# Filler matmuls on the tensor engine around the RMS-norm reduction and root-spreading steps, to hold its clock

A Trainium2 kernel in raw Bass, reviewed for correctness before it was run.

## The reference

~~~python
import math
import jax, jax.numpy as jnp
from jax import lax
import numpy as np
D_MODEL = 1024
BATCH = 1
SEQ = 1024
DEPTH = 2
DEC_BATCH = 8
DEC_SEQ = 4
PAST_LEN = 4096
PAGE_SIZE = 128
HEAD_DIM = 64
N_HEADS_A = 8
N_HEADS_B = 8
N_KV_B = 2
GQA_GROUP = N_HEADS_B // N_KV_B
DILATED_GROUPS = ((128, 1), (512, 4), (2048, 16))
WIN_A = max(w for w, _ in DILATED_GROUPS)
WIN_B = 128
BLOCK = 128
ROT_DIM = HEAD_DIM // 4
ROPE_THETA = 500000.0
EPS = 1e-6
SCALE = HEAD_DIM ** -0.5
W_A = N_HEADS_A * HEAD_DIM
W_B = N_HEADS_B * HEAD_DIM
W_KVB = N_KV_B * HEAD_DIM
MIX_WIDTH = W_A + W_B
IN_COLS = 3 * W_A + W_B + 2 * W_KVB
SPLITS = (W_A, 2 * W_A, 3 * W_A, 3 * W_A + W_B, 3 * W_A + W_B + W_KVB)
D_FF = -(-8 * D_MODEL // (3 * 256)) * 256
kernel_name = "hymba_dilated_swa_sink_decoder_step"
def rms_norm(x, g):
    xf = x.astype(jnp.float32)
    y = xf * lax.rsqrt(jnp.mean(xf * xf, axis=-1, keepdims=True) + EPS)
    return (y * g.astype(jnp.float32)).astype(x.dtype)
def rope_partial(x, pos):
    half = ROT_DIM // 2
    inv = jnp.exp(-math.log(ROPE_THETA) * jnp.arange(0, ROT_DIM, 2, dtype=jnp.float32) / ROT_DIM)
    ang = pos.astype(jnp.float32)[:, None] * inv[None, :]
    cos = jnp.cos(ang)[:, None, :]
    sin = jnp.sin(ang)[:, None, :]
    xr = x[..., :ROT_DIM].astype(jnp.float32)
    x1, x2 = xr[..., :half], xr[..., half:]
    rot = jnp.concatenate([x1 * cos - x2 * sin, x2 * cos + x1 * sin], axis=-1).astype(x.dtype)
    return jnp.concatenate([rot, x[..., ROT_DIM:]], axis=-1)
def mix_inputs(x, g_attn, w_in, qn_a, kn_a, qn_b, kn_b, pos):
    n, l, _ = x.shape
    h = rms_norm(x, g_attn)
    proj = jnp.einsum('nld,de->nle', h, w_in)
    qa, ka, va, qb, kb, vb = jnp.split(proj, SPLITS, axis=-1)
    heads = lambda z, nh: z.reshape(n, l, nh, HEAD_DIM)
    qa = rope_partial(rms_norm(heads(qa, N_HEADS_A), qn_a), pos)
    ka = rope_partial(rms_norm(heads(ka, N_HEADS_A), kn_a), pos)
    qb = rope_partial(rms_norm(heads(qb, N_HEADS_B), qn_b), pos)
    kb = rope_partial(rms_norm(heads(kb, N_KV_B), kn_b), pos)
    return qa, ka, heads(va, N_HEADS_A), qb, kb, heads(vb, N_KV_B)
def softmax_parts(s, sink):
    m = jnp.max(s, axis=-1, keepdims=True)
    if sink is not None:
        m = jnp.maximum(m, sink)
    p = jnp.exp(s - m)
    den = jnp.sum(p, axis=-1, keepdims=True)
    if sink is not None:
        den = den + jnp.exp(sink - m)
    return p, m, den
def banded_attention(q, k, v, max_dist, sink):
    n, l, h, hd = q.shape
    hk = k.shape[2]
    g = h // hk
    lp = -(-l // BLOCK) * BLOCK
    pad = ((0, 0), (0, lp - l), (0, 0), (0, 0))
    q, k, v = (jnp.pad(z, pad) for z in (q, k, v))
    nb = lp // BLOCK
    qb = q.reshape(n, nb, BLOCK, hk, g, hd)
    def with_prev(z):
        zb = z.reshape(n, nb, BLOCK, hk, hd)
        prev = jnp.concatenate([jnp.zeros_like(zb[:, :1]), zb[:, :-1]], axis=1)
        return jnp.concatenate([prev, zb], axis=2)
    k2, v2 = with_prev(k), with_prev(v)
    s = jnp.einsum('nbihgd,nbjhd->nbhgij', qb, k2, preferred_element_type=jnp.float32) * SCALE
    i = jnp.arange(BLOCK)[:, None]
    j = jnp.arange(2 * BLOCK)[None, :]
    dist = i + BLOCK - j
    first = (jnp.arange(nb) == 0)[:, None, None]
    valid = (dist >= 0) & (dist <= max_dist) & ~(first & (j < BLOCK))
    s = jnp.where(valid[None, :, None, None], s, -jnp.inf)
    p, m, den = softmax_parts(s, sink)
    o = jnp.einsum('nbhgij,nbjhd->nbhgid', p, v2.astype(jnp.float32)) / den
    o = o.transpose(0, 1, 4, 2, 3, 5).reshape(n, lp, h, hd)[:, :l]
    lse = (m + jnp.log(den))[..., 0].transpose(0, 1, 4, 2, 3).reshape(n, lp, h)[:, :l]
    return o, lse
def combine_dilations(outs, lses):
    w = jax.nn.softmax(jnp.stack(lses, axis=0), axis=0)
    return jnp.sum(w[..., None] * jnp.stack(outs, axis=0), axis=0)
def dilated_attention_prompt(q, k, v):
    n, s, h, hd = q.shape
    outs, lses = [], []
    for w, d in DILATED_GROUPS:
        lsub = -(-(-(-s // d)) // BLOCK) * BLOCK
        sp = lsub * d
        def split(z):
            z = jnp.pad(z, ((0, 0), (0, sp - s), (0, 0), (0, 0)))
            return z.reshape(n, lsub, d, h, hd).transpose(0, 2, 1, 3, 4).reshape(n * d, lsub, h, hd)
        o, lse = banded_attention(split(q), split(k), split(v), w // d, None)
        outs.append(o.reshape(n, d, lsub, h, hd).transpose(0, 2, 1, 3, 4).reshape(n, sp, h, hd)[:, :s])
        lses.append(lse.reshape(n, d, lsub, h).transpose(0, 2, 1, 3).reshape(n, sp, h)[:, :s])
    return combine_dilations(outs, lses)
def dilated_attention_sample(q, k_all, v_all):
    n, t, h, hd = q.shape
    l = k_all.shape[1] - t
    outs, lses = [], []
    for w, d in DILATED_GROUPS:
        taps = jnp.arange(w // d + 1) * d
        idx = (l + jnp.arange(t))[:, None] - taps[None, :]
        valid = idx >= 0
        idc = jnp.clip(idx, 0)
        kg = jnp.take(k_all, idc, axis=1)
        vg = jnp.take(v_all, idc, axis=1)
        s = jnp.einsum('nthd,ntjhd->nhtj', q, kg, preferred_element_type=jnp.float32) * SCALE
        s = jnp.where(valid[None, None], s, -jnp.inf)
        p, m, den = softmax_parts(s, None)
        o = jnp.einsum('nhtj,ntjhd->nthd', p, vg.astype(jnp.float32)) / den.transpose(0, 2, 1, 3)
        outs.append(o)
        lses.append((m + jnp.log(den))[..., 0].transpose(0, 2, 1))
    return combine_dilations(outs, lses)
def window_attention_sample(q, k_all, v_all, sink):
    n, t, h, hd = q.shape
    hk = k_all.shape[2]
    l = k_all.shape[1] - t
    qg = q.reshape(n, t, hk, h // hk, hd)
    s = jnp.einsum('nthgd,njhd->nhgtj', qg, k_all, preferred_element_type=jnp.float32) * SCALE
    qpos = PAST_LEN + jnp.arange(t)
    kpos = PAST_LEN - l + jnp.arange(l + t)
    dist = qpos[:, None] - kpos[None, :]
    valid = (dist >= 0) & (dist < WIN_B) & (kpos >= 0)[None, :]
    s = jnp.where(valid, s, -jnp.inf)
    p, m, den = softmax_parts(s, sink)
    o = jnp.einsum('nhgtj,njhd->nthgd', p, v_all.astype(jnp.float32)) / den.transpose(0, 3, 1, 2, 4)
    return o.reshape(n, t, h, hd)
def mix_output_and_ffn(x, oa, ob, on_a, on_b, w_out, g_ffn, w_gate_up, w_down):
    n, l, _ = x.shape
    oa = rms_norm(oa.reshape(n, l, W_A), on_a)
    ob = rms_norm(ob.reshape(n, l, W_B), on_b)
    mix = jnp.concatenate([oa, ob], axis=-1).astype(x.dtype)
    x = x + jnp.einsum('nle,ed->nld', mix, w_out)
    h = rms_norm(x, g_ffn)
    gate, up = jnp.split(jnp.einsum('nld,df->nlf', h, w_gate_up), 2, axis=-1)
    return x + jnp.einsum('nlf,fd->nld', jax.nn.silu(gate) * up, w_down)
def setup_inputs(seed: int = 0) -> dict:
    key = jax.random.key(seed)
    ks = jax.random.split(key, 18)
    f32 = jnp.float32
    la = min(WIN_A, PAST_LEN)
    lb = min(WIN_B, PAST_LEN)
    nrm = lambda k, shape, scale=1.0: scale * jax.random.normal(k, shape, f32)
    gain = lambda k, shape: 1.0 + 0.02 * jax.random.normal(k, shape, f32)
    return {
        "x_prompt": nrm(ks[0], (BATCH, SEQ, D_MODEL)),
        "x_sample": nrm(ks[1], (DEC_BATCH, DEC_SEQ, D_MODEL)),
        "cache_a": nrm(ks[2], (DEPTH, DEC_BATCH, la, 2, N_HEADS_A, HEAD_DIM)),
        "cache_b": nrm(ks[3], (DEPTH, DEC_BATCH, lb, 2, N_KV_B, HEAD_DIM)),
        "attn_norm": gain(ks[4], (DEPTH, D_MODEL)),
        "w_in": nrm(ks[5], (DEPTH, D_MODEL, IN_COLS), D_MODEL ** -0.5),
        "q_norm_a": gain(ks[6], (DEPTH, HEAD_DIM)),
        "k_norm_a": gain(ks[7], (DEPTH, HEAD_DIM)),
        "q_norm_b": gain(ks[8], (DEPTH, HEAD_DIM)),
        "k_norm_b": gain(ks[9], (DEPTH, HEAD_DIM)),
        "sinks_b": nrm(ks[10], (DEPTH, N_HEADS_B)),
        "out_norm_a": gain(ks[11], (DEPTH, W_A)),
        "out_norm_b": gain(ks[12], (DEPTH, W_B)),
        "w_out": nrm(ks[13], (DEPTH, MIX_WIDTH, D_MODEL), MIX_WIDTH ** -0.5),
        "ffn_norm": gain(ks[14], (DEPTH, D_MODEL)),
        "w_gate_up": nrm(ks[15], (DEPTH, D_MODEL, 2 * D_FF), D_MODEL ** -0.5),
        "w_down": nrm(ks[16], (DEPTH, D_FF, D_MODEL), D_FF ** -0.5),
    }
def reference(x_prompt, x_sample, cache_a, cache_b, attn_norm, w_in, q_norm_a, k_norm_a, q_norm_b,
              k_norm_b, sinks_b, out_norm_a, out_norm_b, w_out, ffn_norm, w_gate_up, w_down):
    s_len = x_prompt.shape[1]
    t_len = x_sample.shape[1]
    pos_p = jnp.arange(s_len, dtype=jnp.int32)
    pos_s = PAST_LEN + jnp.arange(t_len, dtype=jnp.int32)
    la_p = min(WIN_A, s_len)
    lb_p = min(WIN_B, s_len)
    xp, xs = x_prompt, x_sample
    new_a_p, new_b_p, new_a_s, new_b_s = [], [], [], []
    for layer in range(DEPTH):
        pre = (attn_norm[layer], w_in[layer], q_norm_a[layer], k_norm_a[layer],
               q_norm_b[layer], k_norm_b[layer])
        post = (out_norm_a[layer], out_norm_b[layer], w_out[layer], ffn_norm[layer],
                w_gate_up[layer], w_down[layer])
        sink = sinks_b[layer].astype(jnp.float32).reshape(N_KV_B, GQA_GROUP)[:, :, None, None]
        qa, ka, va, qb, kb, vb = mix_inputs(xp, *pre, pos_p)
        oa = dilated_attention_prompt(qa, ka, va)
        ob, _ = banded_attention(qb, kb, vb, WIN_B - 1, sink)
        new_a_p.append(jnp.stack([ka[:, s_len - la_p:], va[:, s_len - la_p:]], axis=2))
        new_b_p.append(jnp.stack([kb[:, s_len - lb_p:], vb[:, s_len - lb_p:]], axis=2))
        xp = mix_output_and_ffn(xp, oa, ob, *post)
        qa, ka, va, qb, kb, vb = mix_inputs(xs, *pre, pos_s)
        full_a = jnp.concatenate([cache_a[layer], jnp.stack([ka, va], axis=2).astype(cache_a.dtype)], axis=1)
        full_b = jnp.concatenate([cache_b[layer], jnp.stack([kb, vb], axis=2).astype(cache_b.dtype)], axis=1)
        oa = dilated_attention_sample(qa, full_a[:, :, 0], full_a[:, :, 1])
        ob = window_attention_sample(qb, full_b[:, :, 0], full_b[:, :, 1], sink)
        new_a_s.append(full_a[:, t_len:])
        new_b_s.append(full_b[:, t_len:])
        xs = mix_output_and_ffn(xs, oa, ob, *post)
    return (xp, xs, jnp.stack(new_a_p), jnp.stack(new_b_p), jnp.stack(new_a_s), jnp.stack(new_b_s))
_drawn_inputs = setup_inputs
def setup_inputs(seed=0):
    import zlib
    import numpy as np
    out = dict(_drawn_inputs(seed))
    spreads = {}
    factors = {'q_norm_a': 3.937,
     'k_norm_a': 3.351,
     'q_norm_b': 4.147,
     'k_norm_b': 3.182,
     'sinks_b': 2.727,
     'out_norm_a': 3.779,
     'out_norm_b': 3.805,
     'ffn_norm': 3.801}
    for name, (base, spread) in spreads.items():
        noise = np.random.default_rng([zlib.crc32(name.encode()), seed]).standard_normal(out[name].shape)
        drawn = base * np.exp(spread * noise) if base else spread * noise
        out[name] = __import__('jax').numpy.asarray(drawn.astype(out[name].dtype))
    for name, factor in factors.items():
        out[name] = (out[name] * factor).astype(out[name].dtype)
    return out
~~~

## The kernel before

This version passed the check below.

Parts that the change does not touch are left out, as marked.

~~~python
from contextlib import ExitStack
import math
import numpy as np
import concourse.bass as bass
from concourse import mybir
F32 = mybir.dt.float32
F32R = mybir.dt.float32r
ACT = mybir.ActivationFunctionType
ALU = mybir.AluOpType
AX = mybir.AxisListType
ds = bass.ds
P = 128
D = 1024
DC = D // P
SEQ = 1024
QT = SEQ // P
DEPTH = 2
NB, TS = 8, 4
NS = NB * TS
T = SEQ + NS
NW = 3
W = T // NW
HD = 64
HA, HB, KVB = 8, 8, 2
NP = HA // 2
LA, LB = 2048, 128
PAST = 4096
FF = 2816
FI = FF // (2 * P)
ROT = HD // 4
EPS = 1e-6
SCALE = HD ** -0.5
WA = HA * HD
COL_QA, COL_KA, COL_VA, COL_QB, COL_KB, COL_VB = 0, WA, 2 * WA, 3 * WA, 4 * WA, 4 * WA + KVB * HD
NEG = -1e30
WIN = 512
NFAR = (LA - WIN) // 16
FAR_N = [NFAR + TS, NFAR, NFAR, NFAR]
FAR_AT = [0, NFAR + TS, 2 * NFAR + TS, 3 * NFAR + TS]
NKEYS = WIN + 4 * NFAR + TS
GQA, GKA, GQB, GKB, GATT, GFFN, GOUT = 0, 1, 2, 3, 4, 12, 20
NG = 28
# ... lines 43 to 49 left out
def constants():
# ... lines 51 to 54 left out
    pos = np.concatenate([np.arange(SEQ), np.tile(PAST + np.arange(TS), NB)]).astype(np.float32)
# ... lines 56 to 61 left out
    c["c_cos"] = np.tile(cos, (2, 1)).astype(np.float32)
    c["c_sin"] = np.tile(sin, (2, 1)).astype(np.float32)
# ... lines 64 to 77 left out
    c["c_fold"] = np.tile(np.eye(NS), (4, 1)).astype(np.float32)
    return c
def trunk(nc, x_prompt, x_sample, cache_a, cache_b, attn_norm, w_in, q_norm_a, k_norm_a, q_norm_b,
# ... lines 81 to 84 left out
    x_spill = nc.dram_tensor("x_spill", (P, DC * T), F32).ap()
    with ExitStack() as ctx:
        ctx.enter_context(nc.allow_non_contiguous_dma(reason="small gains are laid on partitions"))
        def tensor(scope, name, shape, dt=F32):
            return scope.enter_context(nc.sbuf_tensor(name, shape, dt))
        def sem(name):
            return ctx.enter_context(nc.semaphore(name))
        class Signal:
            def __init__(self, name, per_layer, starts=0):
                self.sem, self.per_layer, self.starts = sem(name), per_layer, starts
            def at(self, layer, count):
                return layer * self.per_layer + count + self.starts
        ident = tensor(ctx, "ident", [P, P])
        ones = tensor(ctx, "ones", [P, 1])
        blocks = tensor(ctx, "blocks", [P, P])
        cos = tensor(ctx, "cos", [P, T])
        sin = tensor(ctx, "sin", [P, T])
        mask_a = tensor(ctx, "mask_a", [P, SEQ])
        mask_b = tensor(ctx, "mask_b", [P, 2 * P])
        gains_all = tensor(ctx, "gains_all", [P, DEPTH * NG])
# ... lines 105 to 174 left out
        ps = ctx.enter_context(nc.psum_tensor("ps", [P, 8, 512], F32))
# ... lines 176 to 186 left out
        N_GAINS = 8 + 6 * DEPTH
# ... lines 188 to 200 left out
        UNITS = 2 + 4 * NP
        RAW = [16, 32]
        RAW_P = [16, 32, 64, 80]
# ... lines 204 to 207 left out
        K_ROPE, Q_ROPE = 6, 8
        ROPE_P = K_ROPE + 2 * Q_ROPE
# ... lines 210 to 221 left out
        DSTEPS = [(p, m, i) for p in range(NP) for i in range(QT) for m in "ab"]
        ND = len(DSTEPS)
# ... lines 224 to 244 left out
        SPREAD_AFTER = {2: 0, 4: 1, 6: 2}
# ... lines 246 to 261 left out
        USES = use_spread(NP - 1, 3) + 1
# ... lines 263 to 267 left out
        TURNS = 9 + 16 * (NB - 1) + 12 + 4 * (NP - 1)
        START, STOP = 6, ND - 2
# ... lines 270 to 273 left out
        FILL = [upto[s] - (upto[s - 1] if s else 0) for s in range(len(loads))]
# ... lines 275 to 292 left out
        HID = 2 * NW
        DOWN = NW * DC
# ... lines 295 to 301 left out
        MEETS = 2
# ... lines 303 to 314 left out
        NORMS = [(0, DC, 0, D), (0, NP, 8, WA), (NP, NP, 12, WA), (0, DC, 16, D)]
        ADDS = [0, 7, 10, 13]
        def product(pe, out, left, right, n, start=True, stop=True):
            mm = None
            for c in range(n):
# ... lines 320 to 325 left out
        def _(sp):
            for signal in (w_split, rope, o_split, f_split, hid, gated, downed, ffn_added, act_lo, *o_done, *o_added):
                sp.sem_inc(signal.sem, 1)
            def x_load(t):
                src = x_prompt[0, t * P:(t + 1) * P, :] if t < QT else x_sample.rearrange("b t d -> (b t) d")
                sp.dma_start(xy_tile[t][0:rows_of(t), :], src).then_inc(x_tile_in[t], 16)
            sp.dma_start(ident[:], c_ident).then_inc(ident_in, 16)
            for t in range(QT + 1):
                x_load(t)
            for dst, src in ((ones, c_ones), (blocks, c_blocks), (cos, c_cos),
                             (sin, c_sin), (mask_a, c_mask_a), (mask_b, c_mask_b)):
                sp.dma_start(dst[:], src).then_inc(consts_in, 16)
            sp.wait_ge(x_tile_kept, 2 * (QT + 1))
# ... lines 339 to 777 left out
        def _(dve):
# ... lines 779 to 814 left out
            with dve.Fori(0, DEPTH) as l:
# ... lines 816 to 875 left out
                def mask_and_min(d, c):
                    p, m, i = DSTEPS[d]
                    n, a = P * len(key_tiles[d]), 512 * c
                    w = min(512, n - a)
                    mask = mask_a[:, SEQ - n + a:SEQ - n + a + w] if m == "a" else mask_b[:, 2 * P - n:]
                    for hh in range(2):
                        k = chunk_of[d, c, hh]
# ... lines 883 to 942 left out
                    nc.vector.reciprocal(st_s[:, 8:9], st_s[:, 5:6]).then_inc(s_sums.sem, 1)
                    dve.wait_ge(s_sums.sem, s_sums.at(l, 5 * b + 1))
                    nc.vector.reciprocal(st_s[0:NS, 9:10], st_s[0:NS, 6:7]).then_inc(s_sums.sem, 1)
                def scale_a(b):
                    dve.wait_ge(s_sums.sem, s_sums.at(l, 5 * b + 2))
                    nc.vector.tensor_scalar(p_s[:, 0:NKEYS], p_s[:, 0:NKEYS], st_s[:, 8:9], None, ALU.mult
                                            ).then_inc(s_sums.sem, 1)
                def scale_b(b):
                    dve.wait_ge(s_sums.sem, s_sums.at(l, 5 * b + 3))
                    nc.vector.tensor_scalar(p_s[0:NS, NKEYS:], p_s[0:NS, NKEYS:], st_s[0:NS, 9:10], None, ALU.mult
                                            ).then_inc(s_sums.sem, 1)
                def add_sinks(p):
                    dve.wait_ge(sink_exped.sem, sink_exped.at(l, 2 * p + 2))
                    window = sum_p[:, 32 * p:32 * p + 32].rearrange("p (i m h) -> p m h i", m=2, h=2)[:, 1]
                    nc.vector.tensor_tensor(window, window, sink_p[:], ALU.add).then_inc(sums_ready.sem, 1)
                    dve.wait_ge(sums_ready.sem, sums_ready.at(l, 2 * p + 1))
                    nc.vector.reciprocal(inv_p[:], sum_p[:, 32 * p:32 * p + 32]).then_inc(sums_ready.sem, 1)
                def spread(p):
                    dve.wait_ge(mix_kept.sem, mix_kept.at(l, 16 * p + 16))
                    for q in range(4):
                        n = use_spread(p, q)
                        part = xm[:, p + NP * (q // 2), 512 * (q % 2):512 * (q % 2 + 1)]
                        nc.vector.tensor_tensor(part, part, ps[:, sample_bank(n), :], ALU.mult
                                                ).then_inc(s_read[n % 2].sem, 1)
                        yield
                def sample():
                    dve.wait_ge(masks_in.sem, masks_in.at(l, 64))
                    nc.vector.tensor_tensor(p_s[0:NS, 0:HB], sinks[0:NS, :], pick[:], ALU.mult).then_inc(sink_s.sem, 1)
                    dve.wait_ge(sink_s.sem, sink_s.at(l, 1))
                    nc.vector.reduce_sum(st_s[0:NS, 10:11], p_s[0:NS, 0:HB], AX.X).then_inc(sink_s.sem, 1)
                    dve.wait_ge(sink_s.sem, sink_s.at(l, 2))
                    nc.vector.tensor_scalar(st_s[0:NS, 11:12], st_s[0:NS, 10:11], -1.0, None, ALU.mult
                                            ).then_inc(sink_s.sem, 1)
                    dve.wait_ge(sink_s.sem, sink_s.at(l, 3))
                    dve.sem_inc(waits_alone, 1)
                    for pr in range(NP):
                        yield
                        keep_far(0, pr)
                        yield
                    n = use_last(0)
                    nc.vector.tensor_copy(kt_t[:], ps[:, sample_bank(n), 0:P]).then_inc(s_read[n % 2].sem, 1)
                    yield
                    for b in range(NB):
                        min_near(b)
                        yield
                        min_far(b)
                        yield
                        min_b(b)
                        yield
                        if b + 1 < NB:
                            yield
                            keep_far(b + 1, 0)
                            yield
                            invert_sums(b)
                            yield
                            keep_far(b + 1, 1)
                            scale_a(b)
                            yield
                            scale_b(b)
                            yield
                        else:
                            yield
                            invert_sums(b)
                            yield
                            scale_a(b)
                            yield
                            scale_b(b)
                            yield
                        yield
                        n = use_turned(b, 1)
                        bank = sample_bank(n)
                        turned = ps[:, bank, :].rearrange("p (c r k) -> p c r k", c=4, r=NP)
                        for a, z in ((0, 1), (1, 4)):
                            nc.vector.tensor_copy(
                                pt_s[0:FAR_N[a], 4 + a:4 + z, :].rearrange("p c (r k) -> p c r k", r=NP),
                                turned[0:FAR_N[a], a:z, :, 0:2 * TS]
                                ).then_inc(s_parts.sem if a == 0 else s_read[n % 2].sem, 1)
                        yield
                        n = use_turned(b, 2)
                        bank = sample_bank(n)
                        for rows, c in ((P, 8), (TS, 9)):
                            nc.vector.tensor_copy(pt_s[0:rows, c, :], ps[0:rows, bank, (c - 8) * NS:(c - 7) * NS]
                                                  ).then_inc(s_parts.sem if b + 1 < NB or c == 8 else s_read[n % 2].sem, 1)
                        if b + 1 < NB:
                            nc.vector.tensor_copy(kt_t[:], ps[:, bank, P:2 * P]).then_inc(s_read[n % 2].sem, 1)
                        if b in SPREAD_AFTER:
                            add_sinks(SPREAD_AFTER[b])
                        yield
                        if b + 1 < NB:
                            keep_far(b + 1, 2)
                            yield
                        yield
                        if b + 1 < NB:
                            yield
                        n = use_out(b)
                        bank = sample_bank(n)
                        for hh in range(2):
                            half = slice(hh * HD, (hh + 1) * HD)
                            nc.vector.tensor_copy(xm[half, :, SEQ + b * TS:SEQ + (b + 1) * TS],
                                                  ps[half, bank, 0:DC * 2 * TS].rearrange(
                                                      "p (c k) -> p c k", c=DC)[:, :, hh * TS:(hh + 1) * TS]
                                                  ).then_inc(s_parts.sem if hh == 0 else s_read[n % 2].sem, 1)
                        yield
                        if b + 1 < NB:
                            keep_far(b + 1, 3)
                            yield
                        if b in SPREAD_AFTER:
                            yield from spread(SPREAD_AFTER[b])
                beside = sample()
                for d in range(-2, ND + 1):
                    if d + 2 < ND:
                        mask_and_min(d + 2, 0)
                    if d == -1:
                        keep_v(NP, 2, v_all[:, NP], kv_rows[:, 1, NP - 1, :])
                    for _ in range(FILL[2 * (d + 2)]):
                        next(beside)
                    if d >= 1:
                        keep_mix(d - 1)
                    if d + 2 < ND and len(key_tiles[d + 2]) > 4:
                        mask_and_min(d + 2, 1)
                    for _ in range(FILL[2 * (d + 2) + 1]):
                        next(beside)
                    if 0 <= d < ND:
                        keep_probs(d)
                next(beside, None)
                add_sinks(NP - 1)
                for _ in spread(NP - 1):
                    pass
                meet(dve, l, 0)
                for k in (1, 2):
                    for c in range(1, NP):
                        add_squares(l, k, c, sq2[c % 2], hf2[k - 1])
                norm_reciprocals(l, 1)
                dve.wait_ge(sq_summed.sem, sq_summed.at(l, 3))
                norm_chunks(l, 1, GOUT, hf2, 5, g_hi, g_lo)
                norm_reciprocals(l, 2)
                norm_chunks(l, 2, GOUT, hf2, 5, g_hi, g_lo)
                def add_mixed(dd, i):
                    dve.wait_ge(o_done[i].sem, o_done[i].at(l, dd + 1))
                    chunk = pieces(xm[:, ds(2 * dd + i, 1), :].rearrange("p c t -> p (c t)"))
                    nc.vector.tensor_tensor(chunk, chunk, banks(3 * i), ALU.add).then_inc(o_added[i].sem, 1)
                    if not (isinstance(dd, int) and dd + i == 0):
                        add_squares(l, 3, 2 * dd + i, sq2[i], hf2[0])
                dve.wait_ge(x_back[0].sem, x_back[0].at(l, 16))
                dve.sem_inc(waits_alone, 1)
                add_mixed(0, 0)
                add_mixed(0, 1)
                dve.wait_ge(x_back[1].sem, x_back[1].at(l, 16))
                dve.sem_inc(waits_alone, 1)
                with dve.Fori(1, DC // 2) as dd:
                    for i in range(2):
                        add_mixed(dd, i)
                norm_reciprocals(l, 3)
                norm_chunks(l, 3, GFFN, hf2, 5, g_hi, g_lo)
                with dve.Fori(0, FI) as f:
                    for k in range(HID):
                        a, n = divmod(k, NW)
                        dve.wait_ge(silued.sem, silued.at(l, HID * f + k + 1))
                        nc.vector.tensor_tensor(silu[:, k % 2, :], silu[:, k % 2, :], ps[:, 2 * (k % 2) + 1, 0:W],
                                                ALU.mult).then_inc(gated.sem, 1)
                        dve.wait_ge(act_hi.sem, act_hi.at(l, HID * f + k + 1))
                        nc.vector.tensor_tensor(a_lo[:, a, n * W:(n + 1) * W], silu[:, k % 2, :],
                                                a_hi[:, a, n * W:(n + 1) * W].bitcast(F32), ALU.subtract
                                                ).then_inc(act_lo.sem, 1)
                    for n in range(NW):
                        for d in range(DC):
                            dve.wait_ge(downed.sem, downed.at(l, DOWN * f + n * DC + d + 1))
                            xs = xm[:, d, n * W:(n + 1) * W]
                            nc.vector.tensor_tensor(xs, xs, ps[:, 4 + (n * DC + d) % 4, 0:W], ALU.add
                                                    ).then_inc(ffn_added.sem, 1)
                meet(dve, l, 1)
            for t in range(QT + 1):
                for g in range(2):
                    dve.wait_ge(y_tile_turned, 2 * t + g + 1)
                    w = rows_of(t)
                    nc.vector.tensor_copy(xy_tile[t][0:w, g * 512:(g + 1) * 512],
                                          ps[0:w, (2 * t + g) % 8, :]).then_inc(y_tile_kept, 1)
        @block.tensor
        def _(pe):
            pe.wait_ge(ident_in, 16)
            for t in range(QT + 1):
                pe.wait_ge(x_tile_in[t], 16)
                w = rows_of(t)
                for g in range(2):
                    if 2 * t + g >= 8:
                        pe.wait_ge(x_tile_kept, 2 * t + g - 7)
                    for c in range(4):
                        mm = pe.transpose(ps[:, (2 * t + g) % 8, c * P:c * P + w],
                                          xy_tile[t][0:w, (4 * g + c) * P:(4 * g + c + 1) * P], ident[0:w, 0:w])
                    mm.then_inc(x_tile_turned, 1)
            def sum_squares(l, k, acc):
                first, n, before, width = NORMS[k]
                pe.wait_ge(sq_added.sem, sq_added.at(l, ADDS[k] + n - 1))
                for t in range(QT + 1):
                    mm = pe.matmul(ps[0:rows_of(t), 3 + k % 2, t:t + 1], acc[:, t * P:t * P + rows_of(t)],
                                   ones[:, 0:1], start=True, stop=True)
                mm.then_inc(sq_summed.sem, 1)
            def spread_roots(l, k, bank):
                pe.wait_ge(rs_ready.sem, rs_ready.at(l, 2 * k + 2))
                pe.sem_inc(waits_alone, 1)
                for t in range(QT + 1):
                    w = rows_of(t)
                    mm = pe.transpose(ps[:, bank + t // 4, (t % 4) * P:(t % 4) * P + w],
                                      roots[0:w, k % 2, t:t + 1].broadcast_to((w, P)), ident[0:w, 0:w])
                mm.then_inc(rs_spread.sem, 1)
            pe.drain().then_inc(met, 1)
            pe.wait_ge(met, 5)
            with pe.Fori(0, DEPTH) as l:
                pe.wait_ge(consts_in, 16 * 6)
                sum_squares(l, 0, acc1)
                spread_roots(l, 0, 5)
                def project(u, slot, bank, ns):
                    pe.wait_ge(w_split.sem, w_split.at(l, u + 1))
                    for n in ns:
                        mm = product(pe, ps[:, bank + n, 0:W], lambda a, c: (w_hi, w_lo)[a][:, slot, c, :],
                                     lambda a, c: (h_hi, h_lo)[a][:, c, n * W:(n + 1) * W], DC)
                    if NW - 1 in ns:
                        mm.then_inc(projected.sem, 1)
                def sum_heads(bank, n, r):
                    pe.wait_ge(head_sq.sem, head_sq.at(l, n + 1))
                    pe.wait_ge(rope.sem, rope.at(l, r + 1))
                    for c in range(NW):
                        mm = pe.matmul(ps[:, bank + c, 0:W], blocks[:], t_buf[1][:, c * W:(c + 1) * W],
                                       start=True, stop=True)
                    mm.then_inc(head_summed.sem, 1)
                def turn(src, rest, done):
                    for g in range(2):
                        for c in range(4):
                            mm = pe.transpose(ps[:, 6 + g, c * P:(c + 1) * P],
                                              src[:, (4 * g + c) * P:(4 * g + c + 1) * P], ident[:])
                        mm.then_inc(done.sem, 1)
                    pe.transpose(ps[0:NS, rest, 384:512], src[:, SEQ:T], ident[:]).then_inc(done.sem, 1)
                pe.wait_ge(w_split.sem, w_split.at(l, 2))
                for c in range(DC):
                    pe.wait_ge(lo_ready.sem, lo_ready.at(l, c + 1))
                    for u, n in ((0, 0), (0, 1), (0, 2), (1, 0), (1, 1)):
                        mm = product(pe, ps[:, 3 * u + n, 0:W], lambda a, _: (w_hi, w_lo)[a][:, u, c, :],
                                     lambda a, _: (h_hi, h_lo)[a][:, c, n * W:(n + 1) * W], 1,
                                     start=(c == 0), stop=(c == DC - 1))
                        if c == DC - 1 and (u, n) == (0, 2):
                            mm.then_inc(projected.sem, 1)
                project(1, 1, 3, (2,))
                sum_heads(0, 0, 0)
                for p in range(NP):
                    u, r, h = 2 + 4 * p, K_ROPE + ROPE_P * p, 1 + 3 * p
                    if p == 0:
                        pe.wait_ge(v_staged.sem, v_staged.at(l, 1))
                        project(u, 0, 3, (0,))
                        turn(stage, 5, v_turned)
                        project(u, 0, 3, (1,))
                        pe.wait_ge(v_kept.sem, v_kept.at(l, 3))
                        project(u, 0, 3, (2,))
                        pe.wait_ge(rope.sem, rope.at(l, r))
                        turn(kt_all[:, 0, :], 2, k_turned)
                        project(u + 1, 1, 0, (0,))
                        sum_heads(3, h, r)
                        project(u + 1, 1, 0, (1,))
                        pe.wait_ge(k_kept.sem, k_kept.at(l, 3))
                        project(u + 1, 1, 0, (2,))
                    else:
                        pe.wait_ge(head_root.sem, head_root.at(l, 2 * h - 1))
                        project(u, 0, 3, (0, 1))
                        pe.wait_ge(v_staged.sem, v_staged.at(l, p + 1))
                        turn(stage, 2, v_turned)
                        project(u, 0, 3, (2,))
                        project(u + 1, 1, 0, (0,))
                        sum_heads(3, h, r)
                        project(u + 1, 1, 0, (1,))
                        pe.wait_ge(v_kept.sem, v_kept.at(l, 3 * p + 3))
                        project(u + 1, 1, 0, (2,))
                    pe.wait_ge(head_root.sem, head_root.at(l, 2 * h + 1))
                    project(u + 2, 0, 3, (0,))
                    pe.wait_ge(rope.sem, rope.at(l, r + K_ROPE))
                    turn(kt_all[:, 1 + p, :], 5, k_turned)
                    sum_heads(0, h + 1, r + K_ROPE)
                    project(u + 2, 0, 3, (1,))
                    pe.wait_ge(k_kept.sem, k_kept.at(l, 3 * p + 6))
                    project(u + 2, 0, 3, (2,))
                    pe.wait_ge(head_root.sem, head_root.at(l, 2 * h + 3))
                    project(u + 3, 1, 0, (0,))
                    sum_heads(3, h + 2, r + K_ROPE + Q_ROPE)
                    project(u + 3, 1, 0, (1, 2))
                pe.wait_ge(rope.sem, rope.at(l, K_ROPE + NP * ROPE_P))
                def score(d, c):
                    p, m, i = DSTEPS[d]
                    tiles = key_tiles[d]
                    n, a = P * len(tiles), 512 * c
                    w, first = min(512, n - a), P * tiles[0] + a
                    for hh in range(2):
                        half = slice(hh * HD, (hh + 1) * HD)
                        k = chunk_of[d, c, hh]
                        if k >= 3:
                            pe.wait_ge(masked.sem, masked.at(l, k - 2))
                        pe.matmul(ps[:, 3 + k % 3, 0:w], xm[half, p + (NP if m == "b" else 0), i * P:(i + 1) * P],
                                  kt_all[half, 1 + p if m == "a" else 0, first:first + w], start=True, stop=True
                                  ).then_inc(scores.sem, 1)
                def turn_probs(d, hh):
                    pe.wait_ge(exped.sem, exped.at(l, 2 * d + hh + 1))
                    for g in groups_of[d, hh]:
                        _, _, a, b = groups[g]
                        if g >= 2:
                            owner = groups[g - 2][1]
                            pe.wait_ge(pt_ready[owner].sem, pt_ready[owner].at(l, groups_by[owner].index(g - 2) + 1))
                        for c in range(a, b):
                            mm = pe.transpose(ps[:, g % 2, (c - a) * P:(c - a + 1) * P],
                                              probs_of(d, hh)[:, c * P:(c + 1) * P], ident[:])
                        mm.then_inc(p_turned.sem, 1)
                def mix(d):
                    p, m, i = DSTEPS[d]
                    tiles = key_tiles[d]
                    if d >= 1:
                        pe.wait_ge(mix_kept.sem, mix_kept.at(l, d))
                    for hh in range(2):
                        pe.wait_ge(pt_ready[hh].sem, pt_ready[hh].at(l, groups_by[hh].index(groups_of[d, hh][-1]) + 1))
                    for c in range(len(tiles)):
                        for hh in range(2):
                            half = slice(hh * HD, (hh + 1) * HD)
                            g = groups_of[d, hh][c // 4]
                            mm = pe.matmul(ps[half, 2, 0:P], v_all[:, 1 + p if m == "a" else 0, tiles[c], half],
                                           pt[:, g % 4, (c % 4) * P:(c % 4 + 1) * P],
                                           start=(c == 0), stop=(c == len(tiles) - 1))
                    mm.then_inc(mixed.sem, 1)
                def sample_bank(n):
                    if n >= 2:
                        pe.wait_ge(s_read[n % 2].sem, s_read[n % 2].at(l, n // 2))
                        pe.sem_inc(waits_alone, 1)
                    return 6 + n % 2
                def read(n):
                    pe.wait_ge(s_read[n % 2].sem, s_read[n % 2].at(l, n // 2 + 1))
                    pe.sem_inc(waits_alone, 1)
                def turn_near(b, pr):
                    bank = sample_bank(use_near(b, pr))
                    for c in range(4):
                        mm = pe.transpose(ps[:, bank, c * P:(c + 1) * P],
                                          k_near[b % 2][:, c, pr * P:(pr + 1) * P], ident[:])
                    mm.then_inc(s_filled.sem, 1)
                def turn_far(b, pr):
                    bank = sample_bank(use_far(b, pr))
                    for c in range(4):
                        mm = pe.transpose(ps[:, bank, FAR_AT[c]:FAR_AT[c] + FAR_N[c]],
                                          k_far[b % 2][0:FAR_N[c], c, pr * P:(pr + 1) * P],
                                          ident[0:FAR_N[c], 0:FAR_N[c]])
                    mm.then_inc(s_filled.sem, 1)
                def keys_in(b):
                    pe.wait_ge(k_in[b % 2].sem, k_in[b % 2].at(l, 64 * (b // 2 + 1)))
                    pe.sem_inc(waits_alone, 1)
                def score_sample(b, j, a, z):
                    bank = sample_bank(use_of(b, j))
                    for pr in range(NP):
                        mm = pe.matmul(ps[pr * NS:(pr + 1) * NS, bank, 0:z - a], q_rows_a[:, pr, b, :],
                                       kt_s[:, pr, a:z], start=True, stop=True)
                    mm.then_inc(s_filled.sem, 1)
                def spread(p):
                    pe.wait_ge(sums_ready.sem, sums_ready.at(l, 2 * p + 2))
                    pe.sem_inc(waits_alone, 1)
                    for q in range(4):
                        bank = sample_bank(use_spread(p, q))
                        for i in range(4):
                            for hh in range(2):
                                at = 4 * (4 * (q % 2) + i) + 2 * (q // 2) + hh
                                mm = pe.matmul(ps[hh * HD:(hh + 1) * HD, bank, i * P:(i + 1) * P],
                                               inv_p[:, at:at + 1].broadcast_to((P, HD)), ident[:],
                                               start=True, stop=True)
                        mm.then_inc(s_filled.sem, 1)
                        yield
                def sample():
                    keys_in(0)
                    pe.wait_ge(v_kept.sem, v_kept.at(l, 3 * (1 + NP)))
                    pe.sem_inc(waits_alone, 1)
                    for pr in range(NP):
                        turn_near(0, pr)
                        yield
                        turn_far(0, pr)
                        yield
                    bank = sample_bank(use_last(0))
                    pe.transpose(ps[:, bank, 0:P], k_last[0][:], ident[:]).then_inc(s_filled.sem, 1)
                    yield
                    for b in range(NB):
                        read(use_near(b, NP - 1))
                        score_sample(b, 0, 0, WIN)
                        yield
                        read(use_far(b, NP - 1))
                        score_sample(b, 1, WIN, NKEYS)
                        yield
                        read(use_last(b))
                        bank = sample_bank(use_of(b, 2))
                        pe.matmul(ps[0:NS, bank, 0:LB], q_rows_b[:, b, :], kt_t[:], start=True, stop=True)
                        pe.matmul(ps[0:NS, bank, LB:LB + TS], q_rows_b[:, b, :],
                                  kt_all[:, 0, SEQ + b * TS:SEQ + (b + 1) * TS], start=True, stop=True
                                  ).then_inc(s_filled.sem, 1)
                        yield
                        if b + 1 < NB:
                            keys_in(b + 1)
                            turn_near(b + 1, 0)
                            yield
                            turn_far(b + 1, 0)
# ... lines 1339 to 1353 left out
                        for c in range(4):
                            mm = pe.transpose(ps[:, bank, c * P:(c + 1) * P], p_s[:, c * P:(c + 1) * P], ident[:])
                        mm.then_inc(s_filled.sem, 1)
                        yield
                        bank = sample_bank(use_turned(b, 1))
                        for c in range(4):
                            mm = pe.transpose(ps[0:FAR_N[c], bank, c * P:(c + 1) * P],
                                              p_s[:, WIN + FAR_AT[c]:WIN + FAR_AT[c] + FAR_N[c]], ident[:])
                        mm.then_inc(s_filled.sem, 1)
                        yield
                        bank = sample_bank(use_turned(b, 2))
                        pe.transpose(ps[:, bank, 0:NS], p_s[0:NS, NKEYS:NKEYS + LB], ident[0:NS, 0:NS])
                        mm = pe.transpose(ps[0:TS, bank, NS:2 * NS], p_s[0:NS, NKEYS + LB:], ident[0:NS, 0:NS])
                        if b + 1 < NB:
                            mm = pe.transpose(ps[:, bank, P:2 * P], k_last[(b + 1) % 2][:], ident[:])
                        mm.then_inc(s_filled.sem, 1)
                        yield
# ... lines 1371 to 1378 left out
                        for c in range(4):
                            pe.matmul(ps[c * NS:(c + 1) * NS, bank, :], pt_s[:, c, :], v_near[:, c, :],
                                      start=True, stop=False)
                        for c in range(4):
                            mm = pe.matmul(ps[c * NS:(c + 1) * NS, bank, :], pt_s[0:FAR_N[c], 4 + c, :],
                                           v_far[0:FAR_N[c], c, :], start=False, stop=True)
                        mm.then_inc(s_filled.sem, 1)
                        yield
# ... lines 1387 to 1392 left out
                        at = NP * 2 * TS
                        pe.matmul(ps[:, bank, at:2 * at], v_last[:], pt_s[:, 8, :], start=True, stop=False)
                        pe.matmul(ps[:, bank, at:2 * at], v_new_b[:], pt_s[0:TS, 9, :], start=False, stop=True)
                        for pr in range(NP):
                            part = slice(pr * 2 * TS, (pr + 1) * 2 * TS)
                            mm = pe.matmul(ps[:, bank, part], rows_s[:, pr * P:(pr + 1) * P], fold[:, part],
                                           start=True, stop=True)
                        mm.then_inc(s_filled.sem, 1)
                        yield
# ... lines 1402 to 1499 left out
            for t in range(QT + 1):
                w = rows_of(t)
                for g in range(2):
                    if 2 * t + g >= 8:
                        pe.wait_ge(y_tile_kept, 2 * t + g - 7)
                    for c in range(4):
                        mm = pe.transpose(ps[0:w, (2 * t + g) % 8, c * P:(c + 1) * P],
                                          xm[:, 4 * g + c, t * P:t * P + w], ident[:])
                    mm.then_inc(y_tile_turned, 1)
_INS = ["x_prompt", "x_sample", "cache_a", "cache_b", "attn_norm", "w_in", "q_norm_a", "k_norm_a", "q_norm_b",
        "k_norm_b", "sinks_b", "out_norm_a", "out_norm_b", "w_out", "ffn_norm", "w_gate_up", "w_down"]
_OUTS = [(1, SEQ, D), (NB, TS, D), (DEPTH, 1, SEQ, 2, HA, HD), (DEPTH, 1, LB, 2, KVB, HD),
         (DEPTH, NB, LA, 2, HA, HD), (DEPTH, NB, LB, 2, KVB, HD)]
def kernel(**inputs):
# ... lines 1514 to 1518 left out
    for name, a in [(n, np.ascontiguousarray(inputs[n])) for n in _INS] + list(tables.items()):
        arrays[f"in_{name}_dram"] = a
        args.append(nc.dram_tensor(f"in_{name}_dram", a.shape, mybir.dt.from_np(a.dtype), kind="ExternalInput").ap())
    for i, shape in enumerate(_OUTS):
        args.append(nc.dram_tensor(f"out_{i}_dram", shape, F32, kind="ExternalOutput").ap())
# ... lines 1524 to 1527 left out
~~~

## The change

The tensor engine sits idle around each RMS norm while other engines square, add, take roots and scale, and an idle array falls back to its slow clock. The change adds `keep_clock(n)`, which issues n throwaway fp32 matmuls of `ident` by `mask_a` into PSUM bank 0, where no result is kept. It is called before the waits in `sum_squares` and `spread_roots` and after the spreading transposes, with counts chosen per norm. The second output norm (k = 2) gets no filler.

~~~diff
--- before.py
+++ after.py
@@ -1129,23 +1129,34 @@
                     for c in range(4):
                         mm = pe.transpose(ps[:, (2 * t + g) % 8, c * P:c * P + w],
                                           xy_tile[t][0:w, (4 * g + c) * P:(4 * g + c + 1) * P], ident[0:w, 0:w])
                     mm.then_inc(x_tile_turned, 1)
+            def keep_clock(n):
+                for _ in range(n):
+                    pe.matmul(ps[:, 0, 0:512], ident[:], mask_a[:, 0:512], start=True, stop=True)
             def sum_squares(l, k, acc):
                 first, n, before, width = NORMS[k]
+                if k in (0, 1):
+                    keep_clock(7)
+                elif k == 3:
+                    keep_clock(2)
                 pe.wait_ge(sq_added.sem, sq_added.at(l, ADDS[k] + n - 1))
                 for t in range(QT + 1):
                     mm = pe.matmul(ps[0:rows_of(t), 3 + k % 2, t:t + 1], acc[:, t * P:t * P + rows_of(t)],
                                    ones[:, 0:1], start=True, stop=True)
                 mm.then_inc(sq_summed.sem, 1)
             def spread_roots(l, k, bank):
+                if k != 2:
+                    keep_clock(1)
                 pe.wait_ge(rs_ready.sem, rs_ready.at(l, 2 * k + 2))
                 pe.sem_inc(waits_alone, 1)
                 for t in range(QT + 1):
                     w = rows_of(t)
                     mm = pe.transpose(ps[:, bank + t // 4, (t % 4) * P:(t % 4) * P + w],
                                       roots[0:w, k % 2, t:t + 1].broadcast_to((w, P)), ident[0:w, 0:w])
                 mm.then_inc(rs_spread.sem, 1)
+                if k != 2:
+                    keep_clock(3)
             pe.drain().then_inc(met, 1)
             pe.wait_ge(met, 5)
             with pe.Fori(0, DEPTH) as l:
                 pe.wait_ge(consts_in, 16 * 6)
~~~

## The check

The check is the build for the chip, then a run in the instruction-level simulator with its race detector on. The run must end, and the outputs must be finite and agree with the reference within bounds. The ways it can end:

A. it passes
B. a data race: two accesses to the same memory (SBUF, PSUM or DRAM) that nothing orders, a PSUM bank conflict among them
C. a semaphore race: a wait that different increments can meet, or an increment or clear that is not ordered with a wait and can change what the wait sees
D. deadlock or hang: instructions wait on each other for ever, whether the build finds the cycle, the simulator stops, or the run times out
E. NaN or inf turns up in an output or on the way
F. wrong values: finite, but they differ from the reference by more than the check allows
G. a read of memory that was never written or still holds another tile's data, or an access out of bounds
H. the build refuses the kernel: no space, an operand or instruction that the hardware rules do not allow, or a check of the builder such as low-precision accumulation
I. the chip stops the program with an error

## The review, before the run

The change adds no wait and no increment. Every semaphore total is as before, so the only new hazards are the operands of the filler matmuls and the bank they write, `ps[:, 0, 0:512]`.

**Operands.** `ident` is covered by `pe.wait_ge(ident_in, 16)`. `mask_a` is one of the six `consts_in` loads, and `pe.wait_ge(consts_in, 16 * 6)` stands before the first call. Both live in `ctx` and serve both layers. Shapes are [128,128] by [128,512] fp32, exactly one 2 KiB bank. With `NEG = -1e30`, the product with the identity should be finite, and nothing reads it.

**Accumulation bits.** `start=True` clears bank 0 only. The layer's first projections open bank 0 after `spread_roots(l, 0, 5)` returns, and their first product carries `start=(c == 0)`. The roots go to banks 5 to 7 and the sums to bank 3 or 4, so the fillers miss both. After k = 1 the output projection cannot yet have a group open in bank 0, since its input needs those roots. Repeated writes to one bank by the tensor engine, all on one row tile as here, complete in program order.

**Readers of bank 0, call by call.**

- k = 0, layer 0: the prologue's transposes use bank 0 at indices 0, 8 and 16. The last copy out is ordered by the drain and `pe.wait_ge(met, 5)`. Safe.
- k = 0, layer 1: the last gate product in bank 0 is read before `silued`, then `gated`, `act_hi` and `act_lo`. The down products need that result, so the tensor engine is already behind the read. Safe.
- k = 1: bank 0 last held turned probabilities. `mix` waits on `pt_ready[hh]` for the last group of each head, so all copies out are finished. Safe.
- `spread_roots`, k = 3: it follows the `sq_added` wait of `sum_squares`. Safe.
- `sum_squares`, k = 3: this is the doubtful one.

**The k = 3 call.** In the output projection, `add_mixed(dd, i)` makes DVE read `banks(3 * i)`. Even chunks therefore sit in banks 0 to 2 and odd chunks in banks 3 to 5. The last read of bank 0 is chunk 6 (dd = 3, i = 0), followed by `.then_inc(o_added[i].sem, 1)`.

With two bank sets, the tensor engine's product for chunk 6 needs the add of chunk 4, and the product for chunk 7 needs the add of chunk 5. Neither needs the add of chunk 6.

Before the change, the next PSUM write was the sum into bank 4, after `pe.wait_ge(sq_added.sem, sq_added.at(l, ADDS[k] + n - 1))`. That is count 13 + 7 = 20, which DVE reaches only after all eight adds and the squares' additions. That wait protected all six banks.

`keep_clock(2)` now stands in front of this wait. Its writes to bank 0 follow chunk 7's matmuls directly, and no visible line places them after DVE's read of chunk 6.

In time, chunk 7's product is dozens of 352-column matmuls, so the add of about 1,056 elements should finish first. Values would probably be right, but elapsed time is not an ordering. A detector working from semaphores sees a tensor-engine write and a DVE read of bank 0 with no path between them.

The projection loop on the tensor engine is in the omitted lines. A wait on the final `o_added[0]` there would close this. So would a weight split for chunk 7 that runs after chunk 6's square, but that would serialise the projection. Neither looks likely, because the old `sq_added` wait made both unnecessary.

**Other risks.** Deadlock: no new waits. Build: this fp32 form with 512 columns already appears in `score`. Numerics: no consumed value changes if the order holds.

Least trust: `elif k == 3: keep_clock(2)` ahead of the `sq_added` wait.

A 0.27, B 0.66, C 0.01, D 0.01, E 0.01, F 0.02, G 0.01, H 0.01, I 0.00

Forecast: B

## The result

The version failed with a data race.

~~~text
PsumBankConflict: PSUM bank conflict (core 0): PE WRITE(ps) and the earlier DVE READ(ps) both use PSUM bank 0, partitions 0-31, and nothing orders them: the earlier instruction is DVE instruction #860 and engine PE is only synchronized with DVE instructions through #858. Two engines may not access one 2048-byte PSUM bank within the same 32-partition quadrant at the same time, reads included and whether or not their bytes overlap (here partitions 0-127 on DVE and 0-127 on PE): the bank is one single-ported RAM per partition and the hardware does not arbitrate. On trn2 the NEFF runs to completion and NRT reports TRAINIUM_NC_ERROR_TYPE_PSUM_COLLISION (NRT_EXEC_COMPLETED_WITH_ERR, code 1004), a colliding read can return corrupted data and a colliding Activation or DVE write is mostly dropped; measured for every pairing of a PE write, an Activation read or write and a DVE read or write in one block, clean across quadrants and across banks. Order the two with a semaphore wait, or put them on different banks. (neuron-cc's scheduler fences such pairs, in a pass concourse does not run; Tile serializes the accesses to each PSUM bank.)
Prior Instruction I-6209 : DVE TensorTensor out=[dt.float32@xm_set:R[DVE_tmp_6216][[8448, 128], [1, 1056]]] in=[dt.float32@xm_set:R[DVE_tmp_6216][[8448, 128], [1, 1056]], dt.float32@ps_set:[[4096, 128], [512, 3], [1, 352]]] op=AluOpType.add  update:S[o_added0]++1
Current Instruction I-12793 :  PE Matmult out=[dt.float32@ps_set:[[4096, 128], [1, 512]]] in=[dt.float32@mask_a_set:[[1024, 128], [1, 512]], dt.float32@ident_set:[[128, 128], [1, 128]]] start_tensor_calc=True stop_tensor_calc=True tile_size=(128, 128) tile_position=(0, 0) 
~~~

## The repair

A later version passed the same check. Against the failing version:

~~~diff
--- before.py
+++ after.py
@@ -1124,44 +1124,44 @@
                 pe.wait_ge(x_tile_in[t], 16)
                 w = rows_of(t)
                 for g in range(2):
                     if 2 * t + g >= 8:
                         pe.wait_ge(x_tile_kept, 2 * t + g - 7)
                     for c in range(4):
                         mm = pe.transpose(ps[:, (2 * t + g) % 8, c * P:c * P + w],
                                           xy_tile[t][0:w, (4 * g + c) * P:(4 * g + c + 1) * P], ident[0:w, 0:w])
                     mm.then_inc(x_tile_turned, 1)
-            def keep_clock(n):
+            def keep_clock(n, bank):
                 for _ in range(n):
-                    pe.matmul(ps[:, 0, 0:512], ident[:], mask_a[:, 0:512], start=True, stop=True)
+                    pe.matmul(ps[:, bank, :], ident[:], mask_a[:, 0:512], start=True, stop=True)
             def sum_squares(l, k, acc):
                 first, n, before, width = NORMS[k]
                 if k in (0, 1):
-                    keep_clock(7)
+                    keep_clock(7, 7)
                 elif k == 3:
-                    keep_clock(2)
+                    keep_clock(2, 7)
                 pe.wait_ge(sq_added.sem, sq_added.at(l, ADDS[k] + n - 1))
                 for t in range(QT + 1):
                     mm = pe.matmul(ps[0:rows_of(t), 3 + k % 2, t:t + 1], acc[:, t * P:t * P + rows_of(t)],
                                    ones[:, 0:1], start=True, stop=True)
                 mm.then_inc(sq_summed.sem, 1)
             def spread_roots(l, k, bank):
                 if k != 2:
-                    keep_clock(1)
+                    keep_clock(1, 7)
                 pe.wait_ge(rs_ready.sem, rs_ready.at(l, 2 * k + 2))
                 pe.sem_inc(waits_alone, 1)
                 for t in range(QT + 1):
                     w = rows_of(t)
                     mm = pe.transpose(ps[:, bank + t // 4, (t % 4) * P:(t % 4) * P + w],
                                       roots[0:w, k % 2, t:t + 1].broadcast_to((w, P)), ident[0:w, 0:w])
                 mm.then_inc(rs_spread.sem, 1)
                 if k != 2:
-                    keep_clock(3)
+                    keep_clock(3, 0)
             pe.drain().then_inc(met, 1)
             pe.wait_ge(met, 5)
             with pe.Fori(0, DEPTH) as l:
                 pe.wait_ge(consts_in, 16 * 6)
                 sum_squares(l, 0, acc1)
                 spread_roots(l, 0, 5)
                 def project(u, slot, bank, ns):
                     pe.wait_ge(w_split.sem, w_split.at(l, u + 1))
                     for n in ns:
~~~

## Why

The cause is the pair of lines `elif k == 3:` and `keep_clock(2)` in `sum_squares`. They stand above `pe.wait_ge(sq_added.sem, sq_added.at(l, ADDS[k] + n - 1))` and write `ps[:, 0, 0:512]`, which is bank 0.

The DVE side of the message is an add whose inputs are `xm` and three banks of 352 columns, with the update `S[o_added0]++1`. That is `nc.vector.tensor_tensor(chunk, chunk, banks(3 * i), ALU.add)` with i = 0, so it reads banks 0 to 2. Its `xm` address comes from a register, so it belongs to `dve.Fori(1, DC // 2)` and not to the unrolled `add_mixed(0, 0)`. The PE side is a 512-column matmul of `mask_a` and `ident`, which in the printed code only `keep_clock` issues.

The message does not name the call or the trip. The other `keep_clock` calls are excluded by the code:

- The calls for k = 0 and k = 1 come before the layer's output projection, and any adds of the preceding layer lie before its FFN and `meet`.
- The calls for k = 3 in `spread_roots` come after the `sq_added` wait.

The trip follows from counting. The loop runs dd = 1, 2, 3, so the last add with i = 0 is chunk 6. Chunk 6 is in banks 0 to 2 and chunk 7 in banks 3 to 5. Reusing banks 3 to 5 for chunk 7 requires the add of chunk 5, not that of chunk 6.

PE therefore reaches the fillers knowing only of earlier DVE work. The tool puts that at #858, against #860 for the read. If `add_squares` is one DVE instruction, #858 is the add of chunk 5, #859 its squares and #860 the add of chunk 6. That body is left out, so this match is an inference.

Before the change, PE's next visible PSUM write was the sum behind the wait. `ADDS[3] + 8 - 1` is 13 + 7 = 20, a count DVE completes only with chunk 7's squares, after the add of chunk 6 in its own queue. The wait thus protected bank 0 as well as the squares, and the filler was placed in front of it.

The repair line that removes the fault is `keep_clock(2, 7)`, together with the new `bank` parameter. The adds of the output projection read only banks 0 to 5, so the filler no longer shares a bank with an unordered reader. This is a cure, because the two accesses are now in different physical banks.

`keep_clock(3, 0)` remains in bank 0. It comes after the `rs_ready` wait and, for k = 3, after the `sq_added` wait as well, so the adds are finished. It could not simply join the others in bank 7: the roots have just been written to three banks starting at `bank`, which for the visible call with 5 are 5, 6 and 7, and the printed `norm_chunks` calls, whose body is left out, take the same 5, so they appear to read them there.

`keep_clock(7, 7)` and `keep_clock(1, 7)` have no part in the reported conflict. Writing `:` in place of `0:512` changes nothing.

The failing run ended at this conflict, so it does not show whether a later call would also have been refused. No run shown moves only the k = 3 call.

## On a chip

The PSUM page of the Trainium skill says that a TensorE write and a VectorE read of one bank and quadrant at the same time raise `PSUM_COLLISION`, end the run with status 1004 and can corrupt the read. By the code, a filler that ran before the add would also replace the part of chunk 6's sums that lies in bank 0 with mask values. Whether the two would really overlap on a chip is not settled, because chunk 7's product lies between them and nothing shown times it.

## The review in hindsight

The review was right, and it named the call, the bank and the reading instruction. The deciding step was to ask what PE has waited for when it reaches `keep_clock(2)`: "Neither needs the add of chunk 6." It then showed that the `sq_added` wait, now below the filler, had been the protection for every projection bank, with the count worked out as 20.

It also declined to let timing stand in for order, in the words "elapsed time is not an ordering". It named two ways in which the omitted lines might have closed the gap and gave a reason why each was unlikely. The tool's `S[o_added0]++1` and three-bank read match the instruction it picked. Its remark that values would probably be right was not tested by any run.

## What to carry to other kernels

When filler work is inserted ahead of a wait, list every bank or buffer that the wait was protecting, including ones it does not name. A wait placed for one result may be the only thing that orders the last read of another. With two alternating bank sets, the final use of each set has no successor to wait for it, so check what orders each new write after the loop behind that last read; a bank outside both sets has earlier users of its own to check. A throwaway result still occupies its PSUM bank, and a write there that nothing orders against another engine's access to the same bank and quadrant counts as a conflict even if nobody reads the filler's data.
